# A change to a kernel

A Trainium2 kernel in raw Bass. Each change is traced through the code before it is run; then its result is given, and at the end why.

## The reference

~~~python
import jax, jax.numpy as jnp
from jax import lax
import numpy as np
D_MODEL = 1024
BATCH = 1
SEQ = 512
DEPTH = 1
HEAD_DIM = 64
SB_HEADS = 8
DIL_GROUPS = ((128, 1), (512, 4), (2048, 16))
DIL_KV_HEADS = 4
DIL_Q_HEADS = DIL_KV_HEADS * len(DIL_GROUPS)
D_FF = 2816
ROPE_THETA = 10000.0
RMS_EPS = 1e-6
Q_BLOCK = 128
SB_W = SB_HEADS * HEAD_DIM
DQ_W = DIL_Q_HEADS * HEAD_DIM
DKV_W = DIL_KV_HEADS * HEAD_DIM
IN_SIZES = (SB_W, SB_W, SB_W, DQ_W, DKV_W, DKV_W, 2 * D_MODEL)
IN_WIDTH = SB_W * 3 + DQ_W + 2 * DKV_W + 2 * D_MODEL
kernel_name = "hybrid_stickbreak_dilated_macaron"
def rmsnorm(x, g):
    xf = x.astype(jnp.float32)
    y = xf * lax.rsqrt(jnp.mean(xf * xf, axis=-1, keepdims=True) + RMS_EPS)
    return (y * g.astype(jnp.float32)).astype(x.dtype)
def swiglu(h, w1, w3, w2):
    return (jax.nn.silu(h @ w1) * (h @ w3)) @ w2
def split_heads(t, n):
    b, s, _ = t.shape
    return t.reshape(b, s, n, HEAD_DIM).transpose(0, 2, 1, 3)
def merge_heads(t):
    b, h, s, dh = t.shape
    return t.transpose(0, 2, 1, 3).reshape(b, s, h * dh)
def rope(t):
    s, dh = t.shape[2], t.shape[3]
    half = dh // 2
    inv_freq = ROPE_THETA ** (-jnp.arange(half, dtype=jnp.float32) / half)
    ang = jnp.arange(s, dtype=jnp.float32)[:, None] * inv_freq[None, :]
    cos, sin = jnp.cos(ang), jnp.sin(ang)
    tf = t.astype(jnp.float32)
    t1, t2 = tf[..., :half], tf[..., half:]
    out = jnp.concatenate([t1 * cos - t2 * sin, t2 * cos + t1 * sin], axis=-1)
    return out.astype(t.dtype)
def stick_breaking_attention(q, k, v):
    s_len = q.shape[2]
    scale = HEAD_DIM ** -0.5
    outs = []
    for i in range(s_len // Q_BLOCK):
        t0, end = i * Q_BLOCK, (i + 1) * Q_BLOCK
        qb, kb, vb = q[:, :, t0:end], k[:, :, :end], v[:, :, :end]
        z = jnp.einsum('bhqd,bhkd->bhqk', qb, kb).astype(jnp.float32) * scale
        t_pos = t0 + jnp.arange(Q_BLOCK)[:, None]
        s_pos = jnp.arange(end)[None, :]
        strict = s_pos < t_pos
        log_not = jnp.where(strict, jax.nn.log_sigmoid(-z), 0.0)
        between = lax.cumsum(log_not, axis=3, reverse=True) - log_not
        a = jnp.where(strict, jnp.exp(jax.nn.log_sigmoid(z) + between), 0.0)
        outs.append(jnp.einsum('bhqk,bhkd->bhqd', a.astype(vb.dtype), vb))
    return jnp.concatenate(outs, axis=2)
def dilated_window_attention(q, k, v):
    b, _, s_len, dh = q.shape
    n_groups = len(DIL_GROUPS)
    nb = s_len // Q_BLOCK
    scale = HEAD_DIM ** -0.5
    qg = q.reshape(b, n_groups, DIL_KV_HEADS, nb, Q_BLOCK, dh).transpose(3, 1, 0, 2, 4, 5)
    def block(args):
        qblk, t0 = args
        t_pos = t0 + jnp.arange(Q_BLOCK)
        outs, lses = [], []
        for g, (window, dil) in enumerate(DIL_GROUPS):
            m = jnp.arange(window // dil + 1)
            idx = t_pos[:, None] - dil * m[None, :]
            valid = idx >= 0
            idx = jnp.maximum(idx, 0)
            kg = jnp.take(k, idx, axis=2)
            vg = jnp.take(v, idx, axis=2)
            sc = jnp.einsum('bhqd,bhqmd->bhqm', qblk[g], kg).astype(jnp.float32) * scale
            sc = jnp.where(valid, sc, -jnp.inf)
            mx = jnp.max(sc, axis=-1, keepdims=True)
            e = jnp.exp(sc - mx)
            den = jnp.sum(e, axis=-1, keepdims=True)
            p = e / den
            outs.append(jnp.einsum('bhqm,bhqmd->bhqd', p.astype(vg.dtype), vg).astype(jnp.float32))
            lses.append(mx + jnp.log(den))
        alpha = jax.nn.softmax(jnp.stack(lses), axis=0)
        return jnp.sum(alpha * jnp.stack(outs), axis=0).astype(v.dtype)
    t0s = jnp.arange(nb, dtype=jnp.int32) * Q_BLOCK
    o = lax.map(block, (qg, t0s))
    return o.transpose(1, 2, 0, 3, 4).reshape(b, DIL_KV_HEADS, s_len, dh)
def setup_inputs(seed: int = 0) -> dict:
    key = jax.random.key(seed)
    ks = jax.random.split(key, 20)
    def w(k, shape, fan_in):
        return jax.random.normal(k, shape, jnp.float32) * fan_in ** -0.5
    def gain(k, shape):
        return 1.0 + 0.05 * jax.random.normal(k, shape, jnp.float32)
    L = DEPTH
    return {
        "x": jax.random.normal(ks[0], (BATCH, SEQ, D_MODEL), jnp.float32),
        "g_ffn1": gain(ks[1], (L, D_MODEL)),
        "w1_a": w(ks[2], (L, D_MODEL, D_FF), D_MODEL),
        "w3_a": w(ks[3], (L, D_MODEL, D_FF), D_MODEL),
        "w2_a": w(ks[4], (L, D_FF, D_MODEL), D_FF),
        "g_mix": gain(ks[5], (L, D_MODEL)),
        "w_in": w(ks[6], (L, D_MODEL, IN_WIDTH), D_MODEL),
        "b_gate": 0.01 * jax.random.normal(ks[7], (L, 2 * D_MODEL), jnp.float32),
        "w_sb_out": w(ks[8], (L, SB_W, D_MODEL), SB_W),
        "w_dil_out": w(ks[9], (L, DKV_W, D_MODEL), DKV_W),
        "w_o": w(ks[10], (L, D_MODEL, D_MODEL), D_MODEL),
        "g_ffn2": gain(ks[11], (L, D_MODEL)),
        "w1_b": w(ks[12], (L, D_MODEL, D_FF), D_MODEL),
        "w3_b": w(ks[13], (L, D_MODEL, D_FF), D_MODEL),
        "w2_b": w(ks[14], (L, D_FF, D_MODEL), D_FF),
        "g_final": gain(ks[15], (D_MODEL,)),
    }
def reference(x, g_ffn1, w1_a, w3_a, w2_a, g_mix, w_in, b_gate, w_sb_out, w_dil_out, w_o,
              g_ffn2, w1_b, w3_b, w2_b, g_final):
    split_points = [int(p) for p in np.cumsum(IN_SIZES)[:-1]]
    for l in range(DEPTH):
        h = rmsnorm(x, g_ffn1[l])
        x = x + 0.5 * swiglu(h, w1_a[l], w3_a[l], w2_a[l])
        h = rmsnorm(x, g_mix[l])
        proj = h @ w_in[l]
        q_sb, k_sb, v_sb, q_dl, k_dl, v_dl, gate_pre = jnp.split(proj, split_points, axis=-1)
        gates = jax.nn.sigmoid(gate_pre + b_gate[l])
        g_sb, g_dl = gates[..., :D_MODEL], gates[..., D_MODEL:]
        y_sb = stick_breaking_attention(split_heads(q_sb, SB_HEADS), split_heads(k_sb, SB_HEADS),
                                        split_heads(v_sb, SB_HEADS))
        y_sb = merge_heads(y_sb) @ w_sb_out[l]
        y_dl = dilated_window_attention(rope(split_heads(q_dl, DIL_Q_HEADS)),
                                        rope(split_heads(k_dl, DIL_KV_HEADS)),
                                        split_heads(v_dl, DIL_KV_HEADS))
        y_dl = merge_heads(y_dl) @ w_dil_out[l]
        x = x + (g_sb * y_sb + g_dl * y_dl) @ w_o[l]
        h = rmsnorm(x, g_ffn2[l])
        x = x + 0.5 * swiglu(h, w1_b[l], w3_b[l], w2_b[l])
    return rmsnorm(x, g_final)
_drawn_inputs = setup_inputs
def setup_inputs(seed=0):
    import zlib
    import numpy as np
    out = dict(_drawn_inputs(seed))
    spreads = {}
    factors = {'b_gate': 31.981, 'g_ffn2': 3.006}
    for name, (base, spread) in spreads.items():
        noise = np.random.default_rng([zlib.crc32(name.encode()), seed]).standard_normal(out[name].shape)
        drawn = base * np.exp(spread * noise) if base else spread * noise
        out[name] = __import__('jax').numpy.asarray(drawn.astype(out[name].dtype))
    for name, factor in factors.items():
        out[name] = (out[name] * factor).astype(out[name].dtype)
    return out
~~~

## The kernel

This version passes the check below. Parts that the changes do not touch are left out, as marked.

~~~python
from contextlib import ExitStack
import numpy as np
import concourse.bass as bass
from concourse import mybir
P = 128
SEQ = 512
D = 1024
KD = D // P
FF = 2816
NF = FF // P
CHUNKS = ((0, 8), (8, 8), (16, 6))
HD = 64
SB_PAIRS = 4
DL_PAIRS = 2
NG = 3
DIL = 4
BLK = SEQ // P
EPS = 1e-6
NEG = -1e30
RING = 4
FFN_UNITS = 3 * NF + 2
FFN_A = 0
MIX = 2 * NF + len(CHUNKS) * KD
MIX_UNITS = 3 * SB_PAIRS + (NG + 2) * DL_PAIRS
END = MIX + MIX_UNITS
WO = END + 4 * KD
FFN_B = WO + KD
UNITS = FFN_B + 2 * NF + len(CHUNKS) * KD
END_COLS = ((0, 1024), (1024, 1024), (2048, 512), (2560, 256))
SB_BANKS = (((1, 0), (3, 384)), ((2, 0),), ((0, 0),))
SB_WIDTH = (512, 256, 512)
SB_AT = (0, 512, 768)
def chunk_base(base, c):
    return base + sum(2 * n + KD for _, n in CHUNKS[:c])
def unit_width(u):
    for base in (FFN_A, FFN_B):
        for c, (_, n) in enumerate(CHUNKS):
            at = chunk_base(base, c) + 2 * n
            if at <= u < at + KD:
                return n * P
    if END <= u < WO:
        return END_COLS[(u - END) % 4][1]
    return KD * P
def sb_block(i):
    for b, parts in enumerate(SB_BANKS):
        for blk, col in parts:
            if blk == i:
                return b, col
def mix_schedule():
    sb = lambda hp: [MIX + 3 * hp + n for n in range(3)]
# ... lines 51 to 71 left out
    fill = []
    for n, u in enumerate(dl(1)):
        fill += [[("Ua", u)], [("Ub", u)] + ([("fin", u - 1)] if n else [])]
    fill[-1].append(("fin", dl(1)[-1]))
    for j in range(2 * DL_PAIRS):
        for r in range(DIL):
            s.append(("dscores", (j, r)))
            if r == 1 and j:
                s.append(("dy", j - 1))
            if fill:
                s += fill.pop(0)
            if fill and r % 4 == 0:
                s += fill.pop(0)
            s.append(("dturn", (j, r)))
        s.append(("dpv", j))
    s.append(("dy", 2 * DL_PAIRS - 1))
    return s
MIX_STEPS = mix_schedule()
FINS = [w for kind, w in MIX_STEPS if kind == "fin"]
def mix_kind(u):
    n = u - MIX
    if n < 3 * SB_PAIRS:
        return ("q", "k", "v")[n % 3], n // 3, 0
    n -= 3 * SB_PAIRS
    g = n % (NG + 2)
    return ("rq" if g < NG else ("rk", "rv")[g - NG]), n // (NG + 2), min(g, NG - 1)
ROPES = [u for u in FINS if mix_kind(u)[0] in ("rq", "rk")]
TURNED = [u for u in FINS if mix_kind(u)[0] not in ("q", "k")]
def build(nc, A, out):
    F32, F32R, BF16 = mybir.dt.float32, mybir.dt.float32r, mybir.dt.bfloat16
    ALU, ACT, AX = mybir.AluOpType, mybir.ActivationFunctionType, mybir.AxisListType
    ctx = ExitStack()
    with ctx:
        def sb(name, shape, dt=F32, where=ctx):
            return where.enter_context(nc.sbuf_tensor(name, shape, dt))
        def sem(name):
            return ctx.enter_context(nc.semaphore(name))
# ... lines 109 to 114 left out
        rstd = sb("rstd", [P, SEQ])
        gains = sb("gains", [P, 4, KD])
        bias = sb("bias", [P, 2, KD])
        ones = sb("ones", [P, P])
        cos = sb("cos", [P, SEQ])
        sin = sb("sin", [P, SEQ])
        rot = sb("rot", [P, P])
# ... lines 122 to 131 left out
        rmax = sb("rmax", [P, 2, 4])
        mean, rden, yraw = rope1, rope1, rope2
        with ExitStack() as ffn:
            sq = sb("sq", [P, KD, SEQ], F32, ffn)
            hid_hi = sb("hid_hi", [P, 8, SEQ], F32R, ffn)
            hid_lo = sb("hid_lo", [P, 8, SEQ], F32R, ffn)
            gate = sb("gate", [P, 2, SEQ], F32, ffn)
# ... lines 139 to 142 left out
        with ExitStack() as mix:
            ys_hi = sb("ys_hi", [P, SB_PAIRS, SEQ], F32R, mix)
            ys_lo = sb("ys_lo", [P, SB_PAIRS, SEQ], F32R, mix)
            yd_hi = sb("yd_hi", [P, DL_PAIRS, SEQ], F32R, mix)
            yd_lo = sb("yd_lo", [P, DL_PAIRS, SEQ], F32R, mix)
            with ExitStack() as att:
# ... lines 149 to 159 left out
                def dl_buffers(jp, where):
                    dq_hi[jp] = sb(f"dq_hi{jp}", [P, NG, SEQ], F32R, where)
                    dq_lo[jp] = sb(f"dq_lo{jp}", [P, NG, SEQ], F32R, where)
                    dk_hi[jp] = sb(f"dk_hi{jp}", [P, SEQ], F32R, where)
                    dk_lo[jp] = sb(f"dk_lo{jp}", [P, SEQ], F32R, where)
                    dv_hi[jp] = sb(f"dv_hi{jp}", [P, DIL, 3, HD], F32R, where)
                    dv_lo[jp] = sb(f"dv_lo{jp}", [P, DIL, 3, HD], F32R, where)
                dl_buffers(0, att)
                with ExitStack() as s:
                    sq_hi = sb("sq_hi", [P, 2, SEQ], F32R, s)
                    sq_lo = sb("sq_lo", [P, 2, SEQ], F32R, s)
                    sk_hi = sb("sk_hi", [P, 2, SEQ], F32R, s)
                    sk_lo = sb("sk_lo", [P, 2, SEQ], F32R, s)
                    sv_hi = sb("sv_hi", [P, 2, BLK, P], F32R, s)
                dl_buffers(1, att)
            with ExitStack() as end:
                mg_hi = sb("mg_hi", [P, KD, SEQ], F32R, end)
                mg_lo = sb("mg_lo", [P, KD, SEQ], F32R, end)
                gpre = sb("gpre", [P, 2, SEQ], F32, end)
                gsig = sb("gsig", [P, 2, SEQ], F32, end)
                part = sb("part", [P, 2, SEQ], F32, end)
                merged = sb("merged", [P, 2, SEQ], F32, end)
        acc = [ctx.enter_context(nc.psum_tensor(f"acc{i}", [P, SEQ], F32)) for i in range(RING)]
        bank = [ctx.enter_context(nc.psum_tensor(f"bank{i}", [P, SEQ], F32)) for i in range(4)]
        x_loaded = [sem(f"x_loaded{k}") for k in range(KD)]
        const_loaded = sem("const_loaded")
# ... lines 186 to 188 left out
        unit_done = sem("unit_done")
        acc_read = [sem(f"acc_read{i}") for i in range(RING)]
        consts_made = sem("consts_made")
        sq_done = sem("sq_done")
        xg_hi_done = sem("xg_hi_done")
        xg_lo_done = sem("xg_lo_done")
        sumsq_done = sem("sumsq_done")
        mean_done = sem("mean_done")
        rms_done = sem("rms_done")
        rstd_done = sem("rstd_done")
# ... lines 199 to 206 left out
        op_lo_done = sem("op_lo_done")
# ... lines 208 to 226 left out
        dpv_done = sem("dpv_done")
# ... lines 228 to 230 left out
        gate_done = sem("gate_done")
        merge_step = sem("merge_step")
        mg_hi_done = sem("mg_hi_done")
        mg_lo_done = sem("mg_lo_done")
        y_ready = sem("y_ready")
        out_stored = sem("out_stored")
        N_CONST = 11
        def reads(u0, i):
            n = len([u for u in range(u0 % RING, u0, RING) if not MIX <= u < END])
            return n + i
        block = ctx.enter_context(nc.Block())
        @block.sync
        def _(sp):
            def load(u0, i, src):
                s = u0 % RING
                if u0 >= RING:
                    sp.wait_ge(wlo_done, 4 * i + (u0 - RING + 1))
                sp.dma_start(w_raw[:, s, 0:src.shape[-1]], src).then_inc(w_loaded[s], 16)
            def ffn(base, w13, w2, first):
                for c, (f0, n) in enumerate(CHUNKS):
                    u = chunk_base(base, c)
                    i0 = 0
                    if first and c == 0:
                        i0 = 1
                    if i0 == 1:
                        u += RING
                    with sp.Fori(0, n // 2 - i0) as i:
                        for j in range(4):
                            load(u + j, i, w13[4 * i + (2 * f0 + 4 * i0 + j)])
                    u += 4 * (n // 2 - i0)
                    for m in range(KD):
                        load(u + m, 0, w2[m, :, f0 * P:(f0 + n) * P])
            sp.dma_start(gains[:], A["gains"]).then_inc(const_loaded, 16)
            for k in range(KD):
                sp.dma_start(x[:, k, :], A["xT"][:, k, :]).then_inc(x_loaded[k], 16)
                if k < RING:
# ... lines 267 to 275 left out
            with sp.Fori(0, (MIX_UNITS - 2) // 4) as i:
                for j in range(4):
                    load(MIX + j, i, A["wmix"][4 * i + j])
            for u in range(END - 2, END):
                load(u, 0, A["wmix"][u - MIX])
            with sp.Fori(0, KD) as m:
                for j, (c, n) in enumerate(END_COLS):
                    load(END + j, m, A["wend"][m, :, c:c + n])
            with sp.Fori(0, KD // 4) as i:
                for j in range(4):
                    load(WO + j, i, A["wo"][4 * i + j])
# ... lines 287 to 292 left out
        def _(act):
            def split_hi(u0, i, width):
                s = u0 % RING
                act.wait_ge(w_loaded[s], 16 * i + 16 * (u0 // RING + 1))
                if u0 >= RING:
                    act.wait_ge(unit_done, 4 * i + (u0 - RING + 1))
                act.activation(w_hi[:, s, 0:width], w_raw[:, s, 0:width], ACT.Copy).then_inc(whi_done, 1)
            def square(m, n):
                act.activation(sq[:, m, :], x[:, m, :], ACT.Square).then_inc(sq_done, 1)
            def rms(n):
                act.wait_ge(mean_done, n + 1)
                act.activation(mean[:], mean[:], ACT.Sqrt).then_inc(rms_done, 1)
# ... lines 305 to 312 left out
                    act.activation(act_gate[:, j, :], gate[:, j, :], ACT.Silu).then_inc(silu_done, 1)
                    act.wait_ge(prod_done, 2 * i + (fbase + j + 1))
                    act.activation(hid_hi[:, 2 * i + (j + c), :], prod[:, j, :], ACT.Copy).then_inc(hid_hi_done, 1)
            def ffn(base, fb, n_norm, last):
                for c, (f0, n) in enumerate(CHUNKS):
                    u = chunk_base(base, c)
                    lastpair = 1 if c == len(CHUNKS) - 1 else 0
                    lo = 1 if c == 0 else 0
                    if lo:
                        up_pair(u, fb + f0, 0, 0, True, n_norm)
                    with act.Fori(lo, n // 2 - lastpair) as i:
                        up_pair(u, fb + f0, 0, i, False)
                    if lastpair:
                        i = n // 2 - 1
                        up_pair(u + 4 * i, fb + f0 + 2 * i, 2 * i, 0, True)
                    u += 2 * n
                    for m in range(KD):
                        if u + m + 2 < UNITS:
                            split_hi(u + m + 2, 0, unit_width(u + m + 2))
                        if c == len(CHUNKS) - 1:
                            act.wait_ge(acc_read[(u + m) % RING], reads(u + m, 0) + 1)
                            square(m, 0)
            act.wait_ge(x_loaded[0], 16)
            square(0, 0)
            split_hi(0, 0, KD * P)
            for k in range(1, KD):
                act.wait_ge(x_loaded[k], 16)
                square(k, 0)
                if k == 1:
                    split_hi(1, 0, KD * P)
            ffn(FFN_A, 0, 0, False)
            for kind, w in MIX_STEPS:
                if kind == "Ua":
                    split_hi(w + 2, 0, unit_width(w + 2))
                elif kind == "norm":
                    rms(w)
                elif kind == "fin":
                    what, pair, g = mix_kind(w)
                    n = w - MIX
                    if what in "qk":
# ... lines 353 to 413 left out
                    rows = slice(HD * (w % 2), HD * (w % 2) + HD)
                    act.wait_ge(dy_step, 2 * w + 2)
                    act.activation(yd_hi[rows, w // 2, :], yraw[rows, :], ACT.Copy).then_inc(yd_hi_done, 1)
            with act.Fori(0, KD) as m:
                for j in range(4):
                    v = END + j + 2
                    split_hi(v, m, unit_width(v))
                    if j < 2:
                        act.wait_ge(acc_read[(END + j) % RING], reads(END + j, m) + 1)
                        act.activation(gsig[:, j, :], gpre[:, j, :], ACT.Sigmoid,
                                       bias=bias[:, j, bass.ds(m, 1)]).then_inc(gate_done, 1)
                act.wait_ge(merge_step, 3 * m + 3)
                act.activation(mg_hi[:, m, :], merged[:, 0, :], ACT.Copy).then_inc(mg_hi_done, 1)
            for m in range(KD):
                split_hi(WO + m + 2, 0, KD * P)
                act.wait_ge(acc_read[(WO + m) % RING], reads(WO + m, 0) + 1)
                square(m, 0)
            ffn(FFN_B, NF, 2, True)
            rms(3)
        @block.vector
        def _(dve):
            def split_lo(u0, i, width):
                s = u0 % RING
                dve.wait_ge(whi_done, 4 * i + (u0 + 1))
                if u0 >= RING:
                    dve.wait_ge(unit_done, 4 * i + (u0 - RING + 1))
                dve.tensor_tensor(w_lo[:, s, 0:width], w_raw[:, s, 0:width], w_hi[:, s, 0:width].bitcast(F32),
                                  ALU.subtract).then_inc(wlo_done, 1)
            def prep(m, n):
                g = gains[:, n, m:m + 1]
                dve.tensor_scalar(xg_hi[:, m, :], x[:, m, :], g, None, ALU.mult).then_inc(xg_hi_done, 1)
                dve.wait_ge(xg_hi_done, KD * n + m + 1)
                dve.scalar_tensor_tensor(xg_lo[:, m, :], x[:, m, :], g, xg_hi[:, m, :].bitcast(F32),
                                         ALU.mult, ALU.subtract).then_inc(xg_lo_done, 1)
            def norm(n):
                dve.wait_ge(sumsq_done, n + 1)
                dve.tensor_scalar(mean[:], bank[0][:], 1.0 / D, EPS, ALU.mult, ALU.add).then_inc(mean_done, 1)
                dve.wait_ge(rms_done, n + 1)
                dve.reciprocal(rstd[:], mean[:]).then_inc(rstd_done, 1)
                dve.wait_ge(rstd_done, n + 1)
# ... lines 454 to 470 left out
            def update_x(u, m, scale):
                s = u % RING
                dve.wait_ge(unit_done, u + 1)
                dve.scalar_tensor_tensor(x[:, m, :], acc[s][:], scale, x[:, m, :], ALU.mult,
                                         ALU.add).then_inc(acc_read[s], 1)
                return s, reads(u, 0)
            def ffn(base, fb, n_norm, n_next):
                for c, (f0, n) in enumerate(CHUNKS):
                    u = chunk_base(base, c)
                    lastpair = 1 if c == len(CHUNKS) - 1 else 0
                    lo = 1 if c == 0 else 0
                    if lo:
                        up_pair(u, fb + f0, 0, 0, True, n_norm)
                    with dve.Fori(lo, n // 2 - lastpair) as i:
                        up_pair(u, fb + f0, 0, i, False)
                    if lastpair:
                        i = n // 2 - 1
                        up_pair(u + 4 * i, fb + f0 + 2 * i, 2 * i, 0, True)
                    u += 2 * n
                    for m in range(KD):
                        if u + m + 2 < UNITS:
                            split_lo(u + m + 2, 0, unit_width(u + m + 2))
                        s, before = update_x(u + m, m, 0.5)
                        if c == len(CHUNKS) - 1 and n_next < 3:
                            dve.wait_ge(acc_read[s], before + 1)
                            prep(m, n_next)
            def take_out(w):
                what, pair, g = mix_kind(w)
                if w - 2 >= MIX:
                    dve.wait_ge(op_lo_done, w - 2 - MIX + 1)
                dve.wait_ge(unit_done, w + 1)
                if what == "q":
                    dve.scalar_tensor_tensor(raw[:, w % 2, :], acc[w % RING][:], HD ** -0.5, rstd[:], ALU.mult,
                                             ALU.mult).then_inc(raw_done, 1)
                elif what == "rv":
                    dve.tensor_tensor(raw[:, w % 2, :].rearrange("c (r p) -> c p r", r=DIL),
                                      acc[w % RING][:].rearrange("c (p r) -> c p r", r=DIL),
                                      rstd[:].rearrange("c (p r) -> c p r", r=DIL), ALU.mult).then_inc(raw_done, 1)
                else:
                    dve.tensor_tensor(raw[:, w % 2, :], acc[w % RING][:], rstd[:], ALU.mult).then_inc(raw_done, 1)
            dve.memset(ones[:], 1.0).then_inc(consts_made, 1)
            dve.wait_ge(const_loaded, 16 * N_CONST)
            for k in range(KD):
                dve.wait_ge(x_loaded[k], 16)
                prep(k, 0)
                if k < 2:
                    split_lo(k, 0, KD * P)
            dve.memset(negones[:].bitcast(F32), -1.0).then_inc(consts_made, 1)
            dve.tensor_copy(tri[:], trif).then_inc(consts_made, 1)
            dve.wait_ge(consts_made, 3)
            ffn(FFN_A, 0, 0, 1)
            heads_out = 0
            for kind, w in MIX_STEPS:
                if kind == "Ua":
                    split_lo(w + 2, 0, unit_width(w + 2))
                elif kind == "norm":
                    norm(w)
                    take_out(MIX)
                elif kind == "Ub":
                    if w != MIX:
                        take_out(w)
                elif kind == "fin":
# ... lines 533 to 633 left out
                    dve.wait_ge(yd_hi_done, w + 1)
                    dve.tensor_tensor(yd_lo[rows, w // 2, :], yraw[rows, :], yd_hi[rows, w // 2, :].bitcast(F32),
                                      ALU.subtract).then_inc(yd_done, 1)
            with dve.Fori(0, KD) as m:
                for j in range(4):
                    v = END + j + 2
                    split_lo(v, m, unit_width(v))
                    s = (END + j) % RING
                    dve.wait_ge(unit_done, 4 * m + (END + j + 1))
                    if j < 2:
                        dve.tensor_tensor(gpre[:, j, :], acc[s][:], rstd[:], ALU.mult).then_inc(acc_read[s], 1)
                    else:
                        dve.wait_ge(gate_done, 2 * m + (j - 1))
                        dve.tensor_tensor(part[:, j - 2, :], acc[s][:], gsig[:, j - 2, :], ALU.mult).then_inc(acc_read[s], 1)
                for j in (2, 3):
                    dve.wait_ge(acc_read[(END + j) % RING], reads(END + j, m) + 1)
                dve.tensor_tensor(merged[:, 0, :], part[:, 0, :], part[:, 1, :], ALU.add).then_inc(merge_step, 3)
                dve.wait_ge(merge_step, 3 * m + 3)
                dve.wait_ge(mg_hi_done, m + 1)
                dve.tensor_tensor(mg_lo[:, m, :], merged[:, 0, :], mg_hi[:, m, :].bitcast(F32),
                                  ALU.subtract).then_inc(mg_lo_done, 1)
            for m in range(KD):
                split_lo(WO + m + 2, 0, KD * P)
                s, before = update_x(WO + m, m, 1.0)
                dve.wait_ge(acc_read[s], before + 1)
                prep(m, 2)
            ffn(FFN_B, NF, 2, 3)
            norm(3)
            for m in range(KD):
                dve.scalar_tensor_tensor(x[:, m, :], x[:, m, :], gains[:, 3, m:m + 1], rstd[:], ALU.mult,
                                         ALU.mult).then_inc(y_ready, 1)
        @block.gpsimd
        def _(pool):
            for jp in range(DL_PAIRS):
                if jp == 0:
                    pool.wait_ge(raw_done, 1)
                else:
                    pool.wait_ge(pv_done, 2 * SB_PAIRS)
                pool.memset(dv_hi[jp][:, :, 1, :].bitcast(F32), 1.0).then_inc(dv_ones, 1)
                pool.memset(dv_lo[jp][:, :, 1, :].bitcast(F32), 0.0).then_inc(dv_ones, 1)
        @block.tensor
        def _(pe):
            def product(o, w_h, w_l, r_h, r_l, first, last, check=False):
                pe.matmul(o, w_h, r_h, start=first, stop=False, skip_group_check=check)
                pe.matmul(o, w_h, r_l, start=False, stop=False, skip_group_check=check)
                return pe.matmul(o, w_l, r_h, start=False, stop=last, skip_group_check=check)
            def bank_free(u0, i):
                last = u0 - RING
                if last < 0:
                    return
                if not MIX <= last < END or not isinstance(i, int):
                    pe.wait_ge(acc_read[u0 % RING], reads(u0, i))
                    return
                kind = mix_kind(last)[0]
# ... lines 688 to 693 left out
            def unit(u0, i, rhs, ks, before=None, half=None):
                s = u0 % RING
                n = len(ks)
                lo, hi = {None: (0, n), 0: (0, n // 2), 1: (n // 2, n)}[half]
                if half != 1:
                    pe.wait_ge(wlo_done, 4 * i + (u0 + 1))
                    bank_free(u0, i)
                for k in range(lo, hi):
                    if before:
                        before(k)
                    r_h, r_l = rhs(ks[k])
                    mm = product(acc[s][:], w_hi[:, s, k * P:(k + 1) * P], w_lo[:, s, k * P:(k + 1) * P], r_h, r_l,
                                 k == 0, k == n - 1)
                if half != 0:
                    mm.then_inc(unit_done, 1)
            xg = lambda k: (xg_hi[:, k, :], xg_lo[:, k, :])
            hid = lambda k: (hid_hi[:, k, :], hid_lo[:, k, :])
            K8 = list(range(KD))
            def norm(n):
                for k in range(KD):
                    pe.wait_ge(sq_done, KD * n + k + 1)
                    mm = pe.matmul(bank[0][:], ones[:], sq[:, k, :], start=(k == 0), stop=(k == KD - 1))
                mm.then_inc(sumsq_done, 1)
            def ffn(base, fb, n_norm):
                for c, (f0, n) in enumerate(CHUNKS):
                    u = chunk_base(base, c)
                    lo = 0
                    if c == 0:
                        lo = 1
                        unit(u, 0, xg, K8, lambda k: pe.wait_ge(xg_lo_done, KD * n_norm + k + 1))
                        norm(n_norm)
                        for j in (1, 2, 3):
                            unit(u + j, 0, xg, K8)
                    with pe.Fori(lo, n // 2) as i:
                        for j in range(4):
                            unit(u + j, i, xg, K8)
                    u += 2 * n
                    ks = list(range(n))
                    for m in range(4):
                        unit(u + m, 0, hid, ks, (lambda k: pe.wait_ge(hid_lo_done, fb + f0 + k + 1)) if m == 0 else None)
                    for m in range(4, 8):
                        unit(u + m, 0, hid, ks)
# ... lines 736 to 841 left out
                                     pT_hi[:, b, :], pT_lo[:, b, :], b == 0, b == DIL - 1)
                    mm.then_inc(dpv_done, 1)
            pe.wait_ge(yd_done, 2 * DL_PAIRS)
            pe.wait_ge(op_lo_done, MIX_UNITS)
            with pe.Fori(0, KD) as m:
                unit(END, m, xg, K8)
                unit(END + 1, m, xg, K8)
                unit(END + 2, m, lambda k: (ys_hi[:, k, :], ys_lo[:, k, :]), list(range(SB_PAIRS)))
                unit(END + 3, m, lambda k: (yd_hi[:, k, :], yd_lo[:, k, :]), list(range(DL_PAIRS)))
            for m in range(KD):
                unit(WO + m, 0, lambda k: (mg_hi[:, k, :], mg_lo[:, k, :]), K8,
                     (lambda k: pe.wait_ge(mg_lo_done, k + 1)) if m == 0 else None)
# ... lines 854 to 856 left out
    half = HD // 2
# ... lines 858 to 871 left out
    def bf16_bits(v):
        return (np.asarray(v, np.float32).view(np.uint32) >> 16).astype(np.uint16)
# ... lines 874 to 884 left out
def kernel(**inputs):
# ... lines 886 to 888 left out
    def units(w):
        k, m = w.shape
        return w.reshape(k // P, P, m // P, P).transpose(2, 1, 0, 3).reshape(m // P, P, k)
    def pairs(w1, w3):
        return np.stack([units(w1), units(w3)], 1).reshape(2 * NF, P, D)
    win = units(a["w_in"][0])
    SBT, DQT = SB_PAIRS, NG * DL_PAIRS
    order = []
# ... lines 897 to 899 left out
    for jp in range(DL_PAIRS):
        order += [dq + DL_PAIRS * g + jp for g in range(NG)] + [dk + jp, dk + DL_PAIRS + jp]
    gate0 = dk + 2 * DL_PAIRS
    wend = np.concatenate([win[gate0:gate0 + KD], win[gate0 + KD:gate0 + 2 * KD], units(a["w_sb_out"][0]),
                           units(a["w_dil_out"][0])], 2)
    cols = lambda v: v.reshape(-1, P).T
    arrays = {
        "xT": a["x"][0].T.reshape(KD, P, SEQ).transpose(1, 0, 2),
        "gains": np.stack([cols(a[n].reshape(-1)) for n in ("g_ffn1", "g_mix", "g_ffn2", "g_final")], 1),
        "bias": cols(a["b_gate"][0]).reshape(P, 2, KD),
        "w13a": pairs(a["w1_a"][0], a["w3_a"][0]), "w2a": units(a["w2_a"][0]),
        "w13b": pairs(a["w1_b"][0], a["w3_b"][0]), "w2b": units(a["w2_b"][0]),
        "wmix": win[order], "wend": wend, "wo": units(a["w_o"][0]),
    }
    arrays.update(constants())
    arrays = {k: np.ascontiguousarray(v) for k, v in arrays.items()}
    nc = bacc.Bacc("TRN2", target_bir_lowering=False, num_devices=1)
    A = {n: nc.dram_tensor("in_" + n, v.shape, mybir.dt.from_np(v.dtype), kind="ExternalInput").ap()
         for n, v in arrays.items()}
    out = nc.dram_tensor("out", (P, KD, SEQ), mybir.dt.float32, kind="ExternalOutput").ap()
# ... lines 920 to 924 left out
~~~

## The check

Each version is built for the chip and then run in the instruction-level simulator with its race detector on. The run must end, and the outputs must be finite and agree with the reference within bounds. A version can fail by a data race, a semaphore race, a deadlock, NaN or inf, wrong values, a read of memory that it has not written, or a refusal by the build. The simulator fills memory that was never written with NaN and refuses most reads of bytes that still belong to an earlier tile.

## Change 1, to the kernel above

~~~diff
--- before.py
+++ after.py
@@ -22,11 +22,12 @@
 FFN_A = 0
 MIX = 2 * NF + len(CHUNKS) * KD
 MIX_UNITS = 3 * SB_PAIRS + (NG + 2) * DL_PAIRS
-END = MIX + MIX_UNITS
-WO = END + 4 * KD
+GATE = MIX + MIX_UNITS
+END = GATE + KD
+WO = END + 3 * KD
 FFN_B = WO + KD
 UNITS = FFN_B + 2 * NF + len(CHUNKS) * KD
-END_COLS = ((0, 1024), (1024, 1024), (2048, 512), (2560, 256))
+END_COLS = ((0, 1024), (1024, 512), (1536, 256))
 SB_BANKS = (((1, 0), (3, 384)), ((2, 0),), ((0, 0),))
 SB_WIDTH = (512, 256, 512)
 SB_AT = (0, 512, 768)
@@ -39,7 +40,7 @@
             if at <= u < at + KD:
                 return n * P
     if END <= u < WO:
-        return END_COLS[(u - END) % 4][1]
+        return END_COLS[(u - END) % 3][1]
     return KD * P
 def sb_block(i):
     for b, parts in enumerate(SB_BANKS):
@@ -73,15 +74,16 @@
     for n, u in enumerate(dl(1)):
         fill += [[("Ua", u)], [("Ub", u)] + ([("fin", u - 1)] if n else [])]
     fill[-1].append(("fin", dl(1)[-1]))
+    gates = [[(half, u)] for u in range(GATE, END) for half in ("Ua", "Ub")]
     for j in range(2 * DL_PAIRS):
         for r in range(DIL):
             s.append(("dscores", (j, r)))
             if r == 1 and j:
                 s.append(("dy", j - 1))
-            if fill:
-                s += fill.pop(0)
-            if fill and r % 4 == 0:
-                s += fill.pop(0)
+            src = fill if j < 2 else gates
+            for _ in range(2 if j >= 2 or r % 4 == 0 else 1):
+                if src:
+                    s += src.pop(0)
             s.append(("dturn", (j, r)))
         s.append(("dpv", j))
     s.append(("dy", 2 * DL_PAIRS - 1))
@@ -115,6 +117,7 @@
         rstd = sb("rstd", [P, SEQ])
         gains = sb("gains", [P, 4, KD])
         bias = sb("bias", [P, 2, KD])
+        hbias = sb("hbias", [P, 2, KD])
         ones = sb("ones", [P, P])
         cos = sb("cos", [P, SEQ])
         sin = sb("sin", [P, SEQ])
@@ -132,7 +135,8 @@
         rmax = sb("rmax", [P, 2, 4])
         mean, rden, yraw = rope1, rope1, rope2
         with ExitStack() as ffn:
-            sq = sb("sq", [P, KD, SEQ], F32, ffn)
+            ssum = sb("ssum", [P, SEQ], F32, ffn)
+            sq = sb("sq", [P, 2, SEQ], F32, ffn)
             hid_hi = sb("hid_hi", [P, 8, SEQ], F32R, ffn)
             hid_lo = sb("hid_lo", [P, 8, SEQ], F32R, ffn)
             gate = sb("gate", [P, 2, SEQ], F32, ffn)
@@ -164,7 +168,6 @@
                     dk_lo[jp] = sb(f"dk_lo{jp}", [P, SEQ], F32R, where)
                     dv_hi[jp] = sb(f"dv_hi{jp}", [P, DIL, 3, HD], F32R, where)
                     dv_lo[jp] = sb(f"dv_lo{jp}", [P, DIL, 3, HD], F32R, where)
-                dl_buffers(0, att)
                 with ExitStack() as s:
                     sq_hi = sb("sq_hi", [P, 2, SEQ], F32R, s)
                     sq_lo = sb("sq_lo", [P, 2, SEQ], F32R, s)
@@ -172,13 +175,14 @@
                     sk_lo = sb("sk_lo", [P, 2, SEQ], F32R, s)
                     sv_hi = sb("sv_hi", [P, 2, BLK, P], F32R, s)
                 dl_buffers(1, att)
+                with ExitStack() as s:
+                    dl_buffers(0, s)
+                gsb = sb("gsb", [P, KD, SEQ], F32, att)
             with ExitStack() as end:
                 mg_hi = sb("mg_hi", [P, KD, SEQ], F32R, end)
                 mg_lo = sb("mg_lo", [P, KD, SEQ], F32R, end)
-                gpre = sb("gpre", [P, 2, SEQ], F32, end)
-                gsig = sb("gsig", [P, 2, SEQ], F32, end)
+                gdl = sb("gdl", [P, 2, SEQ], F32, end)
                 part = sb("part", [P, 2, SEQ], F32, end)
-                merged = sb("merged", [P, 2, SEQ], F32, end)
         acc = [ctx.enter_context(nc.psum_tensor(f"acc{i}", [P, SEQ], F32)) for i in range(RING)]
         bank = [ctx.enter_context(nc.psum_tensor(f"bank{i}", [P, SEQ], F32)) for i in range(4)]
         x_loaded = [sem(f"x_loaded{k}") for k in range(KD)]
@@ -192,6 +196,9 @@
         sq_done = sem("sq_done")
         xg_hi_done = sem("xg_hi_done")
         xg_lo_done = sem("xg_lo_done")
+        sum_done = sem("sum_done")
+        gains_loaded = sem("gains_loaded")
+        hbias_made = sem("hbias_made")
         sumsq_done = sem("sumsq_done")
         mean_done = sem("mean_done")
         rms_done = sem("rms_done")
@@ -234,9 +241,9 @@
         mg_lo_done = sem("mg_lo_done")
         y_ready = sem("y_ready")
         out_stored = sem("out_stored")
-        N_CONST = 11
+        N_CONST = 10
         def reads(u0, i):
-            n = len([u for u in range(u0 % RING, u0, RING) if not MIX <= u < END])
+            n = len([u for u in range(u0 % RING, u0, RING) if not MIX <= u < GATE])
             return n + i
         block = ctx.enter_context(nc.Block())
         @block.sync
@@ -260,7 +267,7 @@
                     u += 4 * (n // 2 - i0)
                     for m in range(KD):
                         load(u + m, 0, w2[m, :, f0 * P:(f0 + n) * P])
-            sp.dma_start(gains[:], A["gains"]).then_inc(const_loaded, 16)
+            sp.dma_start(gains[:], A["gains"]).then_inc(gains_loaded, 16)
             for k in range(KD):
                 sp.dma_start(x[:, k, :], A["xT"][:, k, :]).then_inc(x_loaded[k], 16)
                 if k < RING:
@@ -276,11 +283,15 @@
             with sp.Fori(0, (MIX_UNITS - 2) // 4) as i:
                 for j in range(4):
                     load(MIX + j, i, A["wmix"][4 * i + j])
-            for u in range(END - 2, END):
+            for u in range(GATE - 2, GATE):
                 load(u, 0, A["wmix"][u - MIX])
-            with sp.Fori(0, KD) as m:
-                for j, (c, n) in enumerate(END_COLS):
-                    load(END + j, m, A["wend"][m, :, c:c + n])
+            with sp.Fori(0, KD // 4) as i:
+                for j in range(4):
+                    load(GATE + j, i, A["wgate"][4 * i + j])
+            with sp.Fori(0, KD // 4) as i:
+                for j in range(12):
+                    c, n = END_COLS[j % 3]
+                    load(END + j, 3 * i, A["wend"][4 * i + j // 3, :, c:c + n])
             with sp.Fori(0, KD // 4) as i:
                 for j in range(4):
                     load(WO + j, i, A["wo"][4 * i + j])
@@ -298,7 +309,10 @@
                     act.wait_ge(unit_done, 4 * i + (u0 - RING + 1))
                 act.activation(w_hi[:, s, 0:width], w_raw[:, s, 0:width], ACT.Copy).then_inc(whi_done, 1)
             def square(m, n):
-                act.activation(sq[:, m, :], x[:, m, :], ACT.Square).then_inc(sq_done, 1)
+                if m >= 3:
+                    act.wait_ge(sum_done, (KD - 1) * n + m - 2)
+                dst = sq[:, m % 2, :] if m else ssum[:]
+                act.activation(dst, x[:, m, :], ACT.Square).then_inc(sq_done, 1)
             def rms(n):
                 act.wait_ge(mean_done, n + 1)
                 act.activation(mean[:], mean[:], ACT.Sqrt).then_inc(rms_done, 1)
@@ -313,7 +327,7 @@
                     act.activation(act_gate[:, j, :], gate[:, j, :], ACT.Silu).then_inc(silu_done, 1)
                     act.wait_ge(prod_done, 2 * i + (fbase + j + 1))
                     act.activation(hid_hi[:, 2 * i + (j + c), :], prod[:, j, :], ACT.Copy).then_inc(hid_hi_done, 1)
-            def ffn(base, fb, n_norm, last):
+            def ffn(base, fb, n_norm, n_next):
                 for c, (f0, n) in enumerate(CHUNKS):
                     u = chunk_base(base, c)
                     lastpair = 1 if c == len(CHUNKS) - 1 else 0
@@ -331,21 +345,26 @@
                             split_hi(u + m + 2, 0, unit_width(u + m + 2))
                         if c == len(CHUNKS) - 1:
                             act.wait_ge(acc_read[(u + m) % RING], reads(u + m, 0) + 1)
-                            square(m, 0)
-            act.wait_ge(x_loaded[0], 16)
-            square(0, 0)
+                            square(m, n_next)
             split_hi(0, 0, KD * P)
-            for k in range(1, KD):
+            for k in range(KD):
                 act.wait_ge(x_loaded[k], 16)
                 square(k, 0)
-                if k == 1:
+                if k == 3:
                     split_hi(1, 0, KD * P)
-            ffn(FFN_A, 0, 0, False)
+            act.preload_act_table_set("silu_and_others")
+            ffn(FFN_A, 0, 0, 1)
             for kind, w in MIX_STEPS:
                 if kind == "Ua":
                     split_hi(w + 2, 0, unit_width(w + 2))
                 elif kind == "norm":
                     rms(w)
+                    act.preload_act_table_set("natural_log_exp_and_others")
+                elif kind == "Ub" and w >= GATE:
+                    act.wait_ge(acc_read[w % RING], reads(w, 0) + 1)
+                    act.wait_ge(hbias_made, 1)
+                    act.activation(gsb[:, w - GATE, :], gsb[:, w - GATE, :], ACT.Tanh, scale=0.5,
+                                   bias=hbias[:, 0, w - GATE:w - GATE + 1]).then_inc(gate_done, 1)
                 elif kind == "fin":
                     what, pair, g = mix_kind(w)
                     n = w - MIX
@@ -414,21 +433,24 @@
                     rows = slice(HD * (w % 2), HD * (w % 2) + HD)
                     act.wait_ge(dy_step, 2 * w + 2)
                     act.activation(yd_hi[rows, w // 2, :], yraw[rows, :], ACT.Copy).then_inc(yd_hi_done, 1)
-            with act.Fori(0, KD) as m:
-                for j in range(4):
-                    v = END + j + 2
-                    split_hi(v, m, unit_width(v))
-                    if j < 2:
-                        act.wait_ge(acc_read[(END + j) % RING], reads(END + j, m) + 1)
-                        act.activation(gsig[:, j, :], gpre[:, j, :], ACT.Sigmoid,
-                                       bias=bias[:, j, bass.ds(m, 1)]).then_inc(gate_done, 1)
-                act.wait_ge(merge_step, 3 * m + 3)
-                act.activation(mg_hi[:, m, :], merged[:, 0, :], ACT.Copy).then_inc(mg_hi_done, 1)
+            for i in range(KD // 4):
+                for j in range(12):
+                    v = END + 12 * i + j + 2
+                    split_hi(v, 0, unit_width(v))
+                    m = 4 * i + j // 3
+                    if j % 3 == 0:
+                        act.wait_ge(acc_read[(END + j) % RING], reads(END + j, 3 * i) + 1)
+                        act.activation(gdl[:, j // 3 % 2, :], gdl[:, j // 3 % 2, :], ACT.Tanh, scale=0.5,
+                                       bias=hbias[:, 1, m:m + 1]).then_inc(gate_done, 1)
+                    if j % 3 == 2:
+                        act.wait_ge(merge_step, m + 1)
+                        act.activation(mg_hi[:, m, :], part[:, 0, :], ACT.Copy, scale=0.5).then_inc(mg_hi_done, 1)
             for m in range(KD):
                 split_hi(WO + m + 2, 0, KD * P)
                 act.wait_ge(acc_read[(WO + m) % RING], reads(WO + m, 0) + 1)
-                square(m, 0)
-            ffn(FFN_B, NF, 2, True)
+                square(m, 2)
+            act.preload_act_table_set("silu_and_others")
+            ffn(FFN_B, NF, 2, 3)
             rms(3)
         @block.vector
         def _(dve):
@@ -445,6 +467,12 @@
                 dve.wait_ge(xg_hi_done, KD * n + m + 1)
                 dve.scalar_tensor_tensor(xg_lo[:, m, :], x[:, m, :], g, xg_hi[:, m, :].bitcast(F32),
                                          ALU.mult, ALU.subtract).then_inc(xg_lo_done, 1)
+            def add_square(m, n):
+                if m:
+                    dve.wait_ge(sq_done, KD * n + m + 1)
+                    if m > 1:
+                        dve.wait_ge(sum_done, (KD - 1) * n + m - 1)
+                    dve.tensor_tensor(ssum[:], ssum[:], sq[:, m % 2, :], ALU.add).then_inc(sum_done, 1)
             def norm(n):
                 dve.wait_ge(sumsq_done, n + 1)
                 dve.tensor_scalar(mean[:], bank[0][:], 1.0 / D, EPS, ALU.mult, ALU.add).then_inc(mean_done, 1)
@@ -491,9 +519,11 @@
                         if u + m + 2 < UNITS:
                             split_lo(u + m + 2, 0, unit_width(u + m + 2))
                         s, before = update_x(u + m, m, 0.5)
-                        if c == len(CHUNKS) - 1 and n_next < 3:
-                            dve.wait_ge(acc_read[s], before + 1)
-                            prep(m, n_next)
+                        if c == len(CHUNKS) - 1:
+                            if n_next < 3:
+                                dve.wait_ge(acc_read[s], before + 1)
+                                prep(m, n_next)
+                            add_square(m, n_next)
             def take_out(w):
                 what, pair, g = mix_kind(w)
                 if w - 2 >= MIX:
@@ -509,12 +539,16 @@
                 else:
                     dve.tensor_tensor(raw[:, w % 2, :], acc[w % RING][:], rstd[:], ALU.mult).then_inc(raw_done, 1)
             dve.memset(ones[:], 1.0).then_inc(consts_made, 1)
-            dve.wait_ge(const_loaded, 16 * N_CONST)
+            dve.wait_ge(gains_loaded, 16)
+            split_lo(0, 0, KD * P)
             for k in range(KD):
                 dve.wait_ge(x_loaded[k], 16)
                 prep(k, 0)
-                if k < 2:
-                    split_lo(k, 0, KD * P)
+                add_square(k, 0)
+                if k == 3:
+                    split_lo(1, 0, KD * P)
+            dve.wait_ge(const_loaded, 16 * N_CONST)
+            dve.tensor_scalar(hbias[:], bias[:], 0.5, None, ALU.mult).then_inc(hbias_made, 1)
             dve.memset(negones[:].bitcast(F32), -1.0).then_inc(consts_made, 1)
             dve.tensor_copy(tri[:], trif).then_inc(consts_made, 1)
             dve.wait_ge(consts_made, 3)
@@ -526,6 +560,11 @@
                 elif kind == "norm":
                     norm(w)
                     take_out(MIX)
+                elif kind == "Ub" and w >= GATE:
+                    dve.wait_ge(unit_done, w + 1)
+                    dve.wait_ge(dpv_done, 2)
+                    dve.tensor_tensor(gsb[:, w - GATE, :], acc[w % RING][:], rstd[:],
+                                      ALU.mult).then_inc(acc_read[w % RING], 1)
                 elif kind == "Ub":
                     if w != MIX:
                         take_out(w)
@@ -634,29 +673,37 @@
                     dve.wait_ge(yd_hi_done, w + 1)
                     dve.tensor_tensor(yd_lo[rows, w // 2, :], yraw[rows, :], yd_hi[rows, w // 2, :].bitcast(F32),
                                       ALU.subtract).then_inc(yd_done, 1)
-            with dve.Fori(0, KD) as m:
-                for j in range(4):
-                    v = END + j + 2
-                    split_lo(v, m, unit_width(v))
-                    s = (END + j) % RING
-                    dve.wait_ge(unit_done, 4 * m + (END + j + 1))
-                    if j < 2:
-                        dve.tensor_tensor(gpre[:, j, :], acc[s][:], rstd[:], ALU.mult).then_inc(acc_read[s], 1)
+            for i in range(KD // 4):
+                for j in range(12):
+                    u, v = END + j, END + 12 * i + j + 2
+                    s = u % RING
+                    m = 4 * i + j // 3
+                    split_lo(v, 0, unit_width(v))
+                    dve.wait_ge(unit_done, 12 * i + (u + 1))
+                    if j % 3 == 0:
+                        dve.tensor_tensor(gdl[:, j // 3 % 2, :], acc[s][:], rstd[:], ALU.mult).then_inc(acc_read[s], 1)
+                    elif j % 3 == 1:
+                        if m:
+                            dve.wait_ge(mg_lo_done, m)
+                        dve.scalar_tensor_tensor(part[:, 0, :], gsb[:, m, :], 1.0, acc[s][:], ALU.add,
+                                                 ALU.mult).then_inc(acc_read[s], 1)
                     else:
-                        dve.wait_ge(gate_done, 2 * m + (j - 1))
-                        dve.tensor_tensor(part[:, j - 2, :], acc[s][:], gsig[:, j - 2, :], ALU.mult).then_inc(acc_read[s], 1)
-                for j in (2, 3):
-                    dve.wait_ge(acc_read[(END + j) % RING], reads(END + j, m) + 1)
-                dve.tensor_tensor(merged[:, 0, :], part[:, 0, :], part[:, 1, :], ALU.add).then_inc(merge_step, 3)
-                dve.wait_ge(merge_step, 3 * m + 3)
-                dve.wait_ge(mg_hi_done, m + 1)
-                dve.tensor_tensor(mg_lo[:, m, :], merged[:, 0, :], mg_hi[:, m, :].bitcast(F32),
-                                  ALU.subtract).then_inc(mg_lo_done, 1)
+                        dve.wait_ge(gate_done, m + (KD + 1))
+                        dve.scalar_tensor_tensor(part[:, 1, :], gdl[:, j // 3 % 2, :], 1.0, acc[s][:], ALU.add,
+                                                 ALU.mult).then_inc(acc_read[s], 1)
+                        dve.wait_ge(acc_read[s], reads(u, 3 * i) + 1)
+                        dve.wait_ge(acc_read[(u - 1) % RING], reads(u - 1, 3 * i) + 1)
+                        dve.tensor_tensor(part[:, 0, :], part[:, 0, :], part[:, 1, :], ALU.add).then_inc(merge_step, 1)
+                        dve.wait_ge(merge_step, m + 1)
+                        dve.wait_ge(mg_hi_done, m + 1)
+                        dve.scalar_tensor_tensor(mg_lo[:, m, :], part[:, 0, :], 0.5, mg_hi[:, m, :].bitcast(F32),
+                                                 ALU.mult, ALU.subtract).then_inc(mg_lo_done, 1)
             for m in range(KD):
                 split_lo(WO + m + 2, 0, KD * P)
                 s, before = update_x(WO + m, m, 1.0)
                 dve.wait_ge(acc_read[s], before + 1)
                 prep(m, 2)
+                add_square(m, 2)
             ffn(FFN_B, NF, 2, 3)
             norm(3)
             for m in range(KD):
@@ -681,7 +728,7 @@
                 last = u0 - RING
                 if last < 0:
                     return
-                if not MIX <= last < END or not isinstance(i, int):
+                if not MIX <= last < GATE:
                     pe.wait_ge(acc_read[u0 % RING], reads(u0, i))
                     return
                 kind = mix_kind(last)[0]
@@ -710,10 +757,8 @@
             hid = lambda k: (hid_hi[:, k, :], hid_lo[:, k, :])
             K8 = list(range(KD))
             def norm(n):
-                for k in range(KD):
-                    pe.wait_ge(sq_done, KD * n + k + 1)
-                    mm = pe.matmul(bank[0][:], ones[:], sq[:, k, :], start=(k == 0), stop=(k == KD - 1))
-                mm.then_inc(sumsq_done, 1)
+                pe.wait_ge(sum_done, (KD - 1) * (n + 1))
+                pe.matmul(bank[0][:], ones[:], ssum[:], start=True, stop=True).then_inc(sumsq_done, 1)
             def ffn(base, fb, n_norm):
                 for c, (f0, n) in enumerate(CHUNKS):
                     u = chunk_base(base, c)
@@ -842,12 +887,13 @@
                                      pT_hi[:, b, :], pT_lo[:, b, :], b == 0, b == DIL - 1)
                     mm.then_inc(dpv_done, 1)
             pe.wait_ge(yd_done, 2 * DL_PAIRS)
-            pe.wait_ge(op_lo_done, MIX_UNITS)
-            with pe.Fori(0, KD) as m:
-                unit(END, m, xg, K8)
-                unit(END + 1, m, xg, K8)
-                unit(END + 2, m, lambda k: (ys_hi[:, k, :], ys_lo[:, k, :]), list(range(SB_PAIRS)))
-                unit(END + 3, m, lambda k: (yd_hi[:, k, :], yd_lo[:, k, :]), list(range(DL_PAIRS)))
+            ys = lambda k: (ys_hi[:, k, :], ys_lo[:, k, :])
+            yd = lambda k: (yd_hi[:, k, :], yd_lo[:, k, :])
+            with pe.Fori(0, KD // 4) as i:
+                for j in range(0, 12, 3):
+                    unit(END + j, 3 * i, xg, K8)
+                    unit(END + j + 1, 3 * i, ys, K8[0:SB_PAIRS])
+                    unit(END + j + 2, 3 * i, yd, K8[0:DL_PAIRS])
             for m in range(KD):
                 unit(WO + m, 0, lambda k: (mg_hi[:, k, :], mg_lo[:, k, :]), K8,
                      (lambda k: pe.wait_ge(mg_lo_done, k + 1)) if m == 0 else None)
@@ -900,7 +946,7 @@
     for jp in range(DL_PAIRS):
         order += [dq + DL_PAIRS * g + jp for g in range(NG)] + [dk + jp, dk + DL_PAIRS + jp]
     gate0 = dk + 2 * DL_PAIRS
-    wend = np.concatenate([win[gate0:gate0 + KD], win[gate0 + KD:gate0 + 2 * KD], units(a["w_sb_out"][0]),
+    wend = np.concatenate([win[gate0 + KD:gate0 + 2 * KD], units(a["w_sb_out"][0]),
                            units(a["w_dil_out"][0])], 2)
     cols = lambda v: v.reshape(-1, P).T
     arrays = {
@@ -909,7 +955,7 @@
         "bias": cols(a["b_gate"][0]).reshape(P, 2, KD),
         "w13a": pairs(a["w1_a"][0], a["w3_a"][0]), "w2a": units(a["w2_a"][0]),
         "w13b": pairs(a["w1_b"][0], a["w3_b"][0]), "w2b": units(a["w2_b"][0]),
-        "wmix": win[order], "wend": wend, "wo": units(a["w_o"][0]),
+        "wmix": win[order], "wgate": win[gate0:gate0 + KD], "wend": wend, "wo": units(a["w_o"][0]),
     }
     arrays.update(constants())
     arrays = {k: np.ascontiguousarray(v) for k, v in arrays.items()}
~~~

### Trace

1. Hunks in order.
 - Constants: GATE=90, END=98, WO=122, FFN_B=130, UNITS=198; `END_COLS` has three entries; `unit_width` uses `% 3`.
 - `mix_schedule`: gate steps fill j=2,3.
 - SBUF: new `hbias`; `ssum` plus two-slot `sq`; `dl_buffers(0)` moved after `dl_buffers(1)`; `gsb` placed over it; `gdl` replaces `gpre`/`gsig`; `merged` gone.
 - Semaphores: `sum_done`, `gains_loaded`, `hbias_made`; N_CONST=10; `reads` excludes MIX..GATE.
 - SP: `wgate` loop; `wend` by twelves.
 - ACT: `square` ring, prologue order, table preloads, Tanh gates, new end loop.
 - DVE: `add_square`, `hbias`, gate step, new end loop.
 - PE: `bank_free` range, one-matmul `norm`, end loop, `op_lo_done` wait removed.
 - Host: `wgate`, narrower `wend`.

2. Unit numbers. MIX=44+24=68 and MIX_UNITS=22, so GATE=90. END=98, WO=98+24=122. The old END was 90 and the old WO was 90+32=122, so FFN_B and everything after it keep their slots and counts.

3. Schedule. `gates` has 8×2=16 entries; j=2,3 have 8 values of r at two pops each, so all 16 are used. `fill` has 10 entries; j=0 pops 2+1+1+1=5 and j=1 pops 5. All `fin` steps still precede j=2.

4. Weight stream. The Ua step of unit 97 splits unit 99; the end loop then splits END+12i+j+2, from 100 to 98+25=123=WO+1; the WO loop goes on from 124. Widths: (v-END)%3 gives 1024, 512, 256, the widths SP loads by `END_COLS[j % 3]`. `wend` is 1024+512+256=1792 wide, last slice 1536..1792. Unit 90 uses slot 2 and ACT waits for 16·(22+1); units 2,6,...,90 are 23 loads. In the loops `3*i` gives `4*(3i)`=12i for `wlo_done`, and each slot is loaded and read three times per 12 units, so `reads(u, 3*i)` rises by three. Second trip, j=11: unit 121, `unit_done` wait 12+109+1=122, correct.

5. acc reuse. For units 90..93 `last` is 86..89, inside the mix range, and takes the mix branch of `bank_free`, whose lines are partly left out. That branch already served mix units, and the fins of 86..89 come before j=2. For 94, `last`=90 waits `acc_read[2] >= reads(94,0)`: 17 ffn reads (2..66) plus unit 90, 18. DVE's gate step increments it, and ACT waits `reads(90,0)+1`=18. END has `last`=94, outside the mix range, so the acc_read branch covers what the removed `op_lo_done` wait covered.

6. Square ring. m=0 writes `ssum`, m=1 slot 1, m=2 slot 0, m=3 slot 1 after `sum_done >= 7n+1`, which is add 1's release of slot 1. m=7 waits 7n+5, add 5. Correct. `add_square(m)` waits `sq_done >= 8n+m+1` and, for m>1, `sum_done >= 7n+m-1`. Across rounds, is `ssum` overwritten while PE reads it? PE's read raises `sumsq_done`, DVE's `mean_done` follows, and ACT's `rms` waits for that before the next round. The round arguments are 0, 1 (n_next), 2 (WO), 3 (n_next), giving 28 sums for PE's `7*(n+1)` at n=3.

7. Prologue cycle? ACT: split_hi(0), squares 0..2, then square 3 waits sum 1. DVE: split_lo(0), prep and add 0,1,...; add 1 needs only square 1. ACT then splits unit 1 after square 3, and DVE splits it after add 3, which needs square 3. No cycle. `prep` needs gains, gated by `wait_ge(gains_loaded, 16)`. One DMA left `const_loaded`, so 10 matches. `hbias` reads `bias` after all ten have landed.

8. Stack aliasing in ffn. `ssum` and `sq` occupy bytes 0..6144, over `ys_hi`. Round 2 writes `ssum` only after `acc_read` of unit WO, behind PE's last `ys` read. Round 1 is consumed by norm(1) before ys exists. `hid_hi` now starts at 6144; its FFN_B writes follow PE units issued after all `ys`, `yd` and `mg` reads, and TensorE completes in order, as the Trainium skill states on its TensorE page.

9. Stack aliasing in att. The `s` block is 4·4096+4096=20480 bytes. `dl_buffers(1)` takes 12288+4096+6144=22528 at the same base, so buffer set 0 starts beyond `s` and is safe to fill while the stick-breaking part runs. `gsb` takes 16384, exactly dq_hi0, dq_lo0, dk_hi0 and dk_lo0. The old size was H+45056 and the new is H+45056, so the only growth is 64 bytes for `hbias`.

10. Does `gsb` overwrite live data? DVE waits `dpv_done >= 2`. PE increments once per `dpv`, and head 1's follows `dscores(1, ...)`, the last use of pair 0's dq and dk buffers. The count is met because `dpv(1)` precedes dscores(2,0).

11. Does `end` cover `gsb`? `end` spans 0..40960 from att's base; `gsb` starts at H+22528. They are disjoint if H, the buffers in lines 149 to 159, is at least 18432. Those lines are left out. Overwriting could otherwise begin in `mg_lo` or `gdl`. This stays the open risk and is not guessed at.

12. Gate data path. DVE reads `gsb[:, 0, :]` in the end loop with no `gate_done` wait. Before that, `split_lo(END+3)` waits `whi_done >= 102`, raised by an ACT copy after all eight gate Tanhs. ACT's queue is strict FIFO, and DVE has also waited on `yd_hi_done`, from an ACT instruction after the gates. For m≥1, the prior trip waited `gate_done >= 9`. At m the `gdl` gate waits m+9, being 8 gates plus m+1.

13. Hazards of `part` and `gdl`. `part[:,0]` is rewritten after `mg_lo_done >= m` and an earlier `mg_hi_done` wait for m. The add waits both acc_read counts. `gdl` alternates with m%2, since four m per trip keep parity, and its last reader two m back was waited through `acc_read`. ACT waits the DVE write before its in-place Tanh. `mg_hi`/`mg_lo` both start from `part` after `merge_step >= m+1`.

14. Loop cycle in the end? ACT stops at `merge_step >= m+1` for j%3==2, having already issued split_hi(u+2). DVE needs that split, unit u and gate m+9; all precede the stop.

15. Values. sigmoid(z)=0.5(1+tanh(z/2)); scale 0.5 and `hbias`=0.5·bias give z/2. (1+t)·y summed and halved in both mg_hi and mg_lo is exact. The host puts the first eight gate blocks (sb) in `wgate` and the next eight in `wend`; bias 0 and 1 match. Operand rules: each new `scalar_tensor_tensor` has one PSUM input.

16. Table preloads: the named sets change the active tables. The Trainium skill says the back end places a load before any activation that needs one; how the builder treats the preload is not shown. Tanh need not be in the named set.

17. Weighing. No printed line gives a fault. The riskiest new access is `gsb` over pair 0's buffers, closed at its front by `dve.wait_ge(dpv_done, 2)`; its tail rests on the unseen size H. The forecast is a pass, with a residual chance of wrong values or a race from that overlap, or of a refusal over the preloads.

Verdict before the run: it passes the check (chance of passing: 82 in 100).

### Result

The version passed the check.

## Why change 1 passed

A near version gave wrong values:

~~~text
output 0 (1, 512, 1024): relative error 1.588e-01 (under 2e-2 is asked for); farthest at (0, 10, 130): -1.655370831489563 for -0.6571594476699829
~~~

From that version to this one:

~~~diff
--- before.py
+++ after.py
@@ -434,13 +434,13 @@
                     act.wait_ge(dy_step, 2 * w + 2)
                     act.activation(yd_hi[rows, w // 2, :], yraw[rows, :], ACT.Copy).then_inc(yd_hi_done, 1)
-            with act.Fori(0, KD // 4) as i:
+            for i in range(KD // 4):
                 for j in range(12):
-                    v = END + j + 2
-                    split_hi(v, 3 * i, unit_width(v))
+                    v = END + 12 * i + j + 2
+                    split_hi(v, 0, unit_width(v))
                     m = 4 * i + j // 3
                     if j % 3 == 0:
                         act.wait_ge(acc_read[(END + j) % RING], reads(END + j, 3 * i) + 1)
                         act.activation(gdl[:, j // 3 % 2, :], gdl[:, j // 3 % 2, :], ACT.Tanh, scale=0.5,
-                                       bias=hbias[:, 1, bass.ds(m, 1)]).then_inc(gate_done, 1)
+                                       bias=hbias[:, 1, m:m + 1]).then_inc(gate_done, 1)
                     if j % 3 == 2:
                         act.wait_ge(merge_step, m + 1)
@@ -674,16 +674,16 @@
                     dve.tensor_tensor(yd_lo[rows, w // 2, :], yraw[rows, :], yd_hi[rows, w // 2, :].bitcast(F32),
                                       ALU.subtract).then_inc(yd_done, 1)
-            with dve.Fori(0, KD // 4) as i:
+            for i in range(KD // 4):
                 for j in range(12):
-                    u, v = END + j, END + j + 2
+                    u, v = END + j, END + 12 * i + j + 2
                     s = u % RING
                     m = 4 * i + j // 3
-                    split_lo(v, 3 * i, unit_width(v))
+                    split_lo(v, 0, unit_width(v))
                     dve.wait_ge(unit_done, 12 * i + (u + 1))
                     if j % 3 == 0:
                         dve.tensor_tensor(gdl[:, j // 3 % 2, :], acc[s][:], rstd[:], ALU.mult).then_inc(acc_read[s], 1)
                     elif j % 3 == 1:
-                        if j == 1:
-                            dve.wait_ge(mg_lo_done, 4 * i)
+                        if m:
+                            dve.wait_ge(mg_lo_done, m)
                         dve.scalar_tensor_tensor(part[:, 0, :], gsb[:, m, :], 1.0, acc[s][:], ALU.add,
                                                  ALU.mult).then_inc(acc_read[s], 1)
~~~

The easiest place to break is the look-ahead across the end of the loop. Each step of `j` splits the weights of the unit two ahead, and the units split by the last two steps of the second trip already belong to the `WO` stage. In this version `v = END + 12 * i + j + 2` is the real unit number: for i=1, j=11 it is 123, `WO + 1`, and `unit_width(123)` returns `KD * P`, 1024 columns.

The near version computed `unit_width(v)` from `v = END + j + 2` on both trips. At j=11 that `v` is `END + 13`, or 111, and 13 % 3 = 1, so the width is 512. `split_hi` and `split_lo` then processed unit 123 over 512 columns only. Columns 512 to 1023 of slot 3 kept the split weights of unit 119, a 1024-wide gate unit. PE's unit `WO + 1` read all eight k blocks, four of them stale.

That corrupts feature block m=1, features 128 to 255; the message's farthest element is at feature 130. Stale bytes had been written, so the values stay finite. The code decides the rule: a width must come from the unit actually split. The `mg_lo_done` wait also differs, but the message does not point to it, and its separate effect was not run.

On a chip. No chip run of this version is shown, and a pass in the simulator leaves that open.

The trace in hindsight. The forecast was right. Step 4 came closest: it ran the look-ahead to "98+25=123=WO+1", but justified widths only by `(v-END)%3`, never by the `KD * P` that units 122 and 123 need. Step 15 is false in "each new `scalar_tensor_tensor` has one PSUM input": the two writing `part` have one, the one writing `mg_lo` has none. Steps 5, 10 and 11 rested partly on left-out lines, and step 16 on unknown builder behaviour. The pass settles that the build accepts the preloads and that no overlap of `end` with `gsb` spoils the checked result; it does not give H.

To carry over. When a loop splits or loads a unit ahead of the one in use, compute the width for the real unit number on the last trip, especially where the look-ahead crosses into a stage with another width pattern.
